# A change to a kernel

A Trainium2 kernel in Tile for eight cores. Each change is traced through the code before it is run; then its result is given, and at the end why.

## The inputs

From the reference program:

~~~python
D_MODEL = 2048
BATCH = 1
SEQ = 256
DEPTH = 1
HEAD_DIM = D_MODEL // 16
FOX_HEADS = 6
SWA_HEADS = 6
SWA_KV_HEADS = 2
MEM_HEADS = 4
MEM_LEN = 256
WINDOW = 128
Q_BLOCK = 128
D_FF = 5632
EPS = 1e-6
NEG_INF = -1e30
FOX_W = FOX_HEADS * HEAD_DIM
SWA_Q_W = SWA_HEADS * HEAD_DIM
SWA_KV_W = SWA_KV_HEADS * HEAD_DIM
MEM_W = MEM_HEADS * HEAD_DIM
MIX_WIDTH = FOX_W + SWA_Q_W + MEM_W
IN_SPLITS = [FOX_W, FOX_W, FOX_W, FOX_HEADS, SWA_Q_W, SWA_KV_W, SWA_KV_W, MEM_W]
IN_WIDTH = int(sum(IN_SPLITS))
IN_CUTS = [int(c) for c in np.cumsum(IN_SPLITS)[:-1]]
kernel_name = "hybrid_fox_swa_memory_macaron"
_drawn_inputs = setup_float32
def setup_float32(seed: int = 0) -> dict:
    key = jax.random.key(0)
    ks = jax.random.split(key, 32)
    f32 = jnp.float32
    def w(k, shape, fan_in):
        return jax.random.normal(k, shape, f32) * (fan_in ** -0.5)
    def gain(k, shape):
        return 1.0 + 0.02 * jax.random.normal(k, shape, f32)
    L = DEPTH
    return {
        "x": jax.random.normal(ks[0], (BATCH, SEQ, D_MODEL), f32),
        "mem": jax.random.normal(ks[1], (BATCH, MEM_LEN, D_MODEL), f32),
        "ffn1_norm": gain(ks[2], (L, D_MODEL)),
        "ffn1_gate": w(ks[3], (L, D_MODEL, D_FF), D_MODEL),
        "ffn1_up": w(ks[4], (L, D_MODEL, D_FF), D_MODEL),
        "ffn1_down": w(ks[5], (L, D_FF, D_MODEL), D_FF),
        "mix_norm": gain(ks[6], (L, D_MODEL)),
        "mem_norm": gain(ks[7], (L, D_MODEL)),
        "w_in": w(ks[8], (L, D_MODEL, IN_WIDTH), D_MODEL),
        "forget_bias": jax.random.uniform(ks[9], (L, FOX_HEADS), f32, 1.0, 4.0),
        "w_mem_k": w(ks[10], (L, D_MODEL, MEM_W), D_MODEL),
        "w_mem_v": w(ks[11], (L, D_MODEL, MEM_W), D_MODEL),
        "fox_q_gain": gain(ks[12], (L, HEAD_DIM)),
        "fox_k_gain": gain(ks[13], (L, HEAD_DIM)),
        "swa_q_gain": gain(ks[14], (L, HEAD_DIM)),
        "swa_k_gain": gain(ks[15], (L, HEAD_DIM)),
        "swa_sinks": jax.random.normal(ks[16], (L, SWA_HEADS), f32),
        "mem_q_gain": gain(ks[17], (L, HEAD_DIM)),
        "mem_k_gain": gain(ks[18], (L, HEAD_DIM)),
        "w_out": w(ks[19], (L, MIX_WIDTH, D_MODEL), MIX_WIDTH),
        "ffn2_norm": gain(ks[20], (L, D_MODEL)),
        "ffn2_gate": w(ks[21], (L, D_MODEL, D_FF), D_MODEL),
        "ffn2_up": w(ks[22], (L, D_MODEL, D_FF), D_MODEL),
        "ffn2_down": w(ks[23], (L, D_FF, D_MODEL), D_FF),
    }
def setup_float32(seed=0):
    import zlib
    import numpy as np
    out = dict(_drawn_inputs(seed))
    spreads = {}
    factors = {'ffn1_norm': 6.214,
     'mix_norm': 6.513,
     'mem_norm': 8.0,
     'fox_q_gain': 8.0,
     'fox_k_gain': 8.0,
     'swa_q_gain': 8.0,
     'swa_k_gain': 8.0,
     'swa_sinks': 103.597,
     'mem_q_gain': 8.0,
     'mem_k_gain': 8.0,
     'ffn2_norm': 7.552}
    for name, (base, spread) in spreads.items():
        noise = np.random.default_rng([zlib.crc32(name.encode()), seed]).standard_normal(out[name].shape)
        drawn = base * np.exp(spread * noise) if base else spread * noise
        out[name] = __import__('jax').numpy.asarray(drawn.astype(out[name].dtype))
    for name, factor in factors.items():
        out[name] = (out[name] * factor).astype(out[name].dtype)
    return out
def setup_inputs():
    return {k: jnp.asarray(v).astype(jnp.bfloat16) for k, v in setup_float32(0).items()}
~~~

## The kernel

This version passes the check below. Parts that the changes do not touch are left out, as marked.

~~~python
import numpy as np
import ml_dtypes
from contextlib import ExitStack
from concourse import bass, mybir
AF = mybir.ActivationFunctionType
ALU = mybir.AluOpType
AX = mybir.AxisListType
f16 = mybir.dt.float16
bf16 = mybir.dt.bfloat16
f32 = mybir.dt.float32
G8 = [list(range(8))]
EPS = 1e-6
NEG = -1e30
AXES = ("core_a", "core_b", "hbm")
FC = 704
HS = 16.0
AHEAD = 760 * 1024
LNEXP = "natural_log_exp_and_others"
SILU = "silu_and_others"
def input_shard_spec():
    col = (None, None, AXES)
    return {
        "ffn1_gate": col, "ffn1_up": col, "ffn1_down": (None, AXES, None),
        "ffn2_gate": col, "ffn2_up": col, "ffn2_down": col,
        "w_out": col,
        "w_mem_k": (None, None, ("core_b", "hbm")),
        "w_mem_v": (None, None, ("core_b", "hbm")),
        "mem": (None, AXES, None),
        "mix_norm": (None, AXES),
        "ffn2_norm": (None, AXES),
    }
# ... lines 32 to 43 left out
TYPES = ("fq", "fk", "sq", "sk", "mq", "mk")
# ... lines 45 to 79 left out
def steps(pid, vals):
    e = vals[0]
    for c in range(1, 8):
        d = vals[c] - vals[c - 1]
        if d:
            e = (pid >= c) * d + e
    return e
def kernel(tc, ins, outs):
    nc = tc.nc
    out = outs[0]
    V, S, T, SY, PO = nc.vector, nc.scalar, nc.tensor, nc.sync, nc.gpsimd
# ... lines 91 to 103 left out
    with ExitStack() as es:
# ... lines 105 to 108 left out
        def bank(tag, shape, dt=f32, name=None):
            return pp.tile(shape, dt, tag=tag, name=name or tag)
        def t_(name, shape, dt=f32, tag=None):
            return sb.tile(shape, dt, tag=tag or name, name=name)
        loads = []
        def load(o, i, **kw):
            ld = SY.dma_start(out=o, in_=i, **kw)
            ahead = 0
            for prev, size in reversed(loads):
                ahead += size
                if ahead >= AHEAD + size:
                    tc.add_manual_dep(ld.ins, prev.ins.name, mybir.DependencyInfo(mybir.DependencyClass.Sync, mybir.DependencyReason.DATA), reason="load pacing")
                    break
            loads.append((ld, 2 * int(np.prod(o.shape))))
            return ld
        queue = []
        def pump(n, after):
            for i in range(n):
                if queue:
                    ld = queue.pop(0)()
                    if i == 0:
                        tc.add_manual_dep(ld.ins, after.ins.name, mybir.DependencyInfo(mybir.DependencyClass.Sync, mybir.DependencyReason.DATA), reason="loads behind the exchange")
        def rng(eng, e, lo, hi):
            return eng.snap(e).with_bounds(min_val=lo, max_val=hi) if not isinstance(e, int) else e
        def rstd_(o, i, n, bias=None):
            S.activation(o, i, AF.Ln, scale=1.0 / n, bias=bias if bias is not None else 0.0)
            S.activation(o, o, AF.Exp, scale=-0.5)
# ... lines 136 to 141 left out
        S.dma_start(out=grow1[:], in_=ins["ffn1_norm"][0].rearrange("(k p) -> k p", p=128))
        identb = t_("identb", [128, 128], bf16)
        S.dma_start(out=identb[:], in_=d_identb[:, :])
# ... lines 145 to 147 left out
        PO.dma_start(out=tab[:], in_=d_tab[bass.ds(pidp, 1), :, :].rearrange("c p n -> (c p) n"))
        ident32 = t_("ident32", [128, 128])
        PO.dma_start(out=ident32[:], in_=d_ident32[:, :])
        grow = t_("grow", [10, 128], bf16)
        PO.dma_start(out=grow[0:2], in_=ins["mix_norm"][0].rearrange("(k p) -> k p", p=128))
        PO.dma_start(out=grow[2:4], in_=ins["ffn2_norm"][0].rearrange("(k p) -> k p", p=128))
# ... lines 154 to 156 left out
        PO.dma_start(out=gmemb[:], in_=ins["mem_norm"][0].rearrange("(q p j) -> p q j", q=4, j=4))
        pos = t_("pos", [128, 2])
        PO.dma_start(out=pos[:], in_=d_pos[:, :])
        fbs = t_("fbs", [128, 12], bf16)
        PO.dma_start(out=fbs[:, 0:6], in_=ins["forget_bias"][0:1, :].to_broadcast([128, 6]))
        PO.dma_start(out=fbs[:, 6:12], in_=ins["swa_sinks"][0:1, :].to_broadcast([128, 6]))
        wgu, mix = {}, {}
        def load_x(tb, c0, c1):
            load(xs[tb][:, c0:c1], xv[:, tb, c0:c1])
        def gu_tiles(ffn, ci, ks):
            w = t_(f"wgu{ffn}_{ci}", [128, 4, 2 * FC], bf16, tag=f"wgu{ci}")
            mx = t_(f"wmx{ffn}_{ci}", [128, 4, 2, 64], bf16, tag=f"wmx{ci}")
            for n, k in enumerate(ks):
                wgu[ffn, k] = (w, n, mx)
            mix[ffn, ci] = (mx, w[:].rearrange("p k (a f) -> p k a f", a=2))
            return w
        def load_gu(ffn, ci, ks, hs=(0, 2)):
            w = wgu[ffn, ks[0]][0]
            for h in hs:
                for part, nm in enumerate(("gate", "up")):
                    src = ins[f"ffn{ffn}_{nm}"][0].rearrange("(k p) f -> p k f", p=128)
                    k0 = ks[h]
                    sl = src[:, k0:k0 + 2, :] if ks[1] - ks[0] == 1 else src[:, k0:k0 + 3:2, :]
                    load(w[:, h:h + 2, part * FC:(part + 1) * FC], sl)
        def mix_copy(ffn, ci, h):
            mx, wv_ = mix[ffn, ci]
            V.tensor_copy(mx[:, h:h + 2], wv_[:, h:h + 2, :, 640:704])
        CH1 = [[4 * c + i for i in range(4)] for c in range(4)]
        CH2 = [[0, 2, 4, 6], [8, 10, 12, 14], [1, 3, 5, 7], [9, 11, 13, 15]]
        for c in range(4):
            gu_tiles(1, c, CH1[c])
# ... lines 188 to 204 left out
        load(masks[:], d_mask[:, :].rearrange("p (a b) -> p a b", a=3))
        negut = t_("negut", [128, 2, 256], f16)
        load(negut[:], d_negu[:, :, :])
        xown = t_("xown", [128, 2, 256], bf16)
        load(xown[:], xv[:, :, bass.ds(pid * 256, 256)])
        w_in = ins["w_in"][0]
        wf = t_("wf", [128, 2, 6], bf16)
        load(wf[:], w_in[bass.ds(pid * 256, 256), 2304:2310].rearrange("(a p) f -> p a f", p=128))
        wd1 = []
        for dc in range(4):
            w = t_(f"wd1_{dc}", [128, 6, 512], bf16, tag=f"wd{dc}")
            cs = slice(dc * 512, dc * 512 + 512)
            load(w[:, 0:3, :], ins["ffn1_down"][0][0:384, cs].rearrange("(j p) d -> p j d", p=128))
            load(w[:, 3:5, :], ins["ffn1_down"][0][384:640, cs].rearrange("(j p) d -> p j d", p=128))
            load(w[0:64, 5, :], ins["ffn1_down"][0][640:704, cs])
            wd1.append(w)
        wi = w_in.rearrange("(k p) f -> p k f", p=128)
        wp = [t_(f"wp{b}", [128, 16, 256], bf16) for b in range(2)]
        for b, cols in enumerate((COL0, COL1)):
            off = rng(SY, steps(pid, cols), 0, 4102 - 256)
            for h in (0, 8):
                ld = lambda b=b, h=h, off=off: load(wp[b][:, h:h + 8, :], wi[:, h:h + 8, bass.ds(off, 256)])
                if b == 0:
                    ld()
                else:
                    queue.append(ld)
        wm = [t_(f"wm{n}", [128, 4, 4, 128], bf16) for n in range(2)]
        for n, nm in enumerate(("w_mem_k", "w_mem_v")):
            queue.append(lambda n=n, nm=nm: load(wm[n][:], ins[nm][0].rearrange("(q p j) f -> p q j f", q=4, j=4)))
        wo = t_("wo", [128, 16, 256], bf16)
        for h in (0, 8):
            queue.append(lambda h=h: load(wo[:, h:h + 8, :], ins["w_out"][0][128 * h:128 * h + 1024].rearrange("(k p) f -> p k f", p=128)))
        for c in range(4):
            gu_tiles(2, c, CH2[c])
        def late_loads():
            for c in range(4):
                ks = CH2[c]
                w = wgu[2, ks[0]][0]
                for h in (0, 2):
                    for part, nm in enumerate(("gate", "up")):
                        src = ins[f"ffn2_{nm}"][0].rearrange("(k p) f -> p k f", p=128)
                        queue.append(lambda w=w, h=h, part=part, src=src, k0=ks[h]: load(w[:, h:h + 2, part * FC:(part + 1) * FC], src[:, k0:k0 + 3:2, :]))
            src = ins["ffn2_down"][0].rearrange("(r f) d -> f r d", f=FC)
            w2 = [t_(f"wd2_{i}", [128, 12, 256], bf16, tag=f"wd{i}") for i in range(4)]
            n = 4
            slots = {(5, r): (0, r) for r in range(4)}
            for jj in range(5):
                for h in (0, 4):
                    i, o = divmod(n, 12)
                    queue.append(lambda i=i, o=o, jj=jj, h=h: load(w2[i][:, o:o + 4, :], src[128 * jj:128 * jj + 128, h:h + 4]))
                    for r in range(4):
                        slots[jj, h + r] = (i, o + r)
                    n += 4
            queue.append(lambda: load(w2[0][0:64, 0:4, :], src[640:704, 0:8:2]))
            queue.append(lambda: load(w2[0][64:128, 0:4, :], src[640:704, 1:8:2]))
            return lambda jj, r: w2[slots[jj, r][0]][:, slots[jj, r][1], :]
        onesb = t_("onesb", [128, 128], bf16)
        V.memset(onesb[:], 1.0)
        ones32 = t_("ones32", [128, 128])
        V.memset(ones32[:], 1.0)
        epst = t_("epst", [128, 1])
        V.memset(epst[:], EPS)
        mhalf = t_("mhalf", [128, 1])
        V.memset(mhalf[:], -0.5)
        sendq = [t_(f"sendq{h}", [128, 10, 128], f16) for h in range(2)]
        for h in range(2):
            PO.memset(sendq[h][:], 0.0)
        pw = bank("t0", [128, 128], f32, "pw")
        for i in range(34):
            T.matmul(pw[:], warm[:], warm[:], start=True, stop=True)
        ident16 = t_("ident16", [128, 128], f16)
        identr = t_("identr", [128, 128], bf16)
        PO.tensor_copy(ident16[:], identb[:])
        PO.tensor_scalar(identr[:], identb[:], 2.0 / HS, None, op0=ALU.mult)
        t18 = t_("t18", [128, 18])
# ... lines 280 to 284 left out
        def split16(dst, col, nm, E=PO):
            lo = t_(nm, [128, 1])
            E.tensor_scalar(dst[:, 0, :], ones32[:], col, None, op0=ALU.mult)
            E.tensor_tensor(lo[:], col, dst[:, 0, 0:1], op=ALU.subtract)
            E.tensor_scalar(dst[:, 1, :], ones32[:], lo[:], None, op0=ALU.mult)
        isq = t_("isq", [128, 2, 128], bf16)
        selc = t_("selc", [112, 128], bf16)
# ... lines 292 to 301 left out
        split16(lfs, tab[:, 40:41], "lfsw")
        S.preload_act_table_set(LNEXP)
        pg1 = bank("t1", [128, 16], bf16, "pg1")
        T.transpose(pg1[:], grow1[:], identb[0:16, 0:16])
        g1 = t_("g1", [128, 16])
# ... lines 307 to 309 left out
        def x_part(h, c):
            parts = ((0, 2, 0), (2, 4, 1)) if h == 0 and c == 0 else ((0, 4, 0),)
            for n, (a, b, act) in enumerate(parts):
                pt = bank(f"t{(n + c) % 2}", [128, b - a, 128], bf16, f"pt{h}{c}{a}")
                for i in range(a, b):
                    k = 4 * c + i
                    T.transpose(pt[:, i - a, :], xs[h][:, k * 128:(k + 1) * 128], identb[:])
                if act:
                    for i in range(a, b):
                        k = 4 * c + i
                        S.activation(xg1[h][:, k, :], pt[:, i - a, :], AF.Copy, scale=g1[:, k:k + 1])
                else:
                    ks = slice(4 * c + a, 4 * c + b)
                    V.tensor_tensor(xg1[h][:, ks, :], pt[:], g1[:, ks].unsqueeze(2).to_broadcast([128, b - a, 128]), op=ALU.mult)
        def x_square(h):
            for c in range(2):
                jk = t_(f"junk{h}{c}", [128, 1024], bf16, tag="mn")
                S.activation(jk[:], xs[h][:, c * 1024:(c + 1) * 1024], AF.Square, accum_out=ssqx[:, h, c:c + 1])
        def gu_banks(ffn):
            return [[bank(f"b{3 * h + i}", [128, 4, 128], f32, f"gu{ffn}_{h}_{i}") for i in range(3)] for h in range(2)]
        class GateUp:
            def __init__(self, ffn, banks, x):
                self.ffn, self.banks, self.x, self.fresh = ffn, banks, x, True
            def mm(self, n, k, last=False):
                w, i, mx = wgu[self.ffn, k]
                c0 = n % 2 * FC + n // 2 * 128
                lhs = w[:, i, c0:c0 + 128] if n < 10 else mx[:, i].rearrange("p a f -> p (a f)")
                T.matmul(self.banks[n // 4][:, n % 4, :], lhs, self.x(k), start=self.fresh and n % 4 == 0, stop=last, skip_group_check=True)
            def go(self, ks):
                for up in range(2):
                    for k in ks:
                        for n in range(up, 10, 2):
                            self.mm(n, k)
                        self.fresh = False
                for k in ks:
                    self.mm(10, k)
            def finish(self, ks, order, rbc, hl):
                pend = None
                for b in order:
# ... lines 349 to 351 left out
                    G = self.banks[b]
                    u = tp.tile([128, 2, 128], f16, tag="u16", name="u16")
                    t1 = tp.tile([128, 2, 128], f32, tag="t1", name="t1")
                    t2 = tp.tile([128, 2, 128], f16, tag="t2", name="t2")
                    S.activation(u[:], G[:, 1:4:2, :] if b < 2 else G[:, 1:3, :], AF.Copy, scale=1.0 / HS)
                    V.tensor_tensor(t1[:], G[:, 0:3:2, :], rbc.unsqueeze(1).to_broadcast([128, 2, 128]), op=ALU.mult)
                    if pend is not None:
                        yield pend[0], pend[1]()
                    if b < 2:
                        S.activation(t2[:], t1[:], AF.Silu)
                    else:
                        S.activation(t2[:, 0, :], t1[:, 0, :], AF.Silu)
                        S.activation(t2[64:128, 1, :], t1[0:64, 1, :], AF.Silu)
                    def mult(b=b, u=u, t2=t2):
                        if b < 2:
                            return V.tensor_tensor(hl[:, 2 * b:2 * b + 2, :], u[:], t2[:], op=ALU.mult)
                        V.tensor_tensor(hl[:, 4, :], u[:, 0, :], t2[:, 0, :], op=ALU.mult)
                        return V.tensor_tensor(hl[0:64, 5, :], u[64:128, 1, :], t2[64:128, 1, :], op=ALU.mult)
                    pend = (b, mult)
                yield pend[0], pend[1]()
        gu1 = [GateUp(1, b, lambda k, h=h: xg1[h][:, k, :]) for h, b in enumerate(gu_banks(1))]
        hl1 = [t_(f"hl1_{h}", [128, 6, 128], f16, tag=f"hl{h}") for h in range(2)]
        def pair(h, q):
            if h == 0:
                mix_copy(1, q // 2, 2 * (q % 2))
            gu1[h].go([2 * q, 2 * q + 1])
        tick = t_("tick", [1, 1])
        def bcast(cc, sem, o, i, then=0, **kw):
            inc = cc.remote_dma_broadcast_einops(o, i, remote_sem=cc.sems[sem], **kw)
            if then:
                pump(then, PO.memset(tick[:], 0.0))
            cc.wait_inc(cc.sems[sem], inc, acquire=[o])
        x_part(0, 0)
        pair(0, 0)
        x_part(1, 0)
# ... lines 387 to 402 left out
        pair(1, 3)
        ssm = t_("ssm", [128, 1])
        jkm = t_("jkm", [128, 512], bf16, tag="mn")
        S.activation(jkm[:], ms[:], AF.Square, accum_out=ssm[:])
        r32 = t_("r32", [128, 32], tag="warm")
        V.tensor_reduce(r32[:], ident32[:].rearrange("p (q r) -> p r q", q=4), axis=AX.X, op=ALU.add)
        same = t_("same", [128, 4, 32], tag="stgn")
        V.tensor_copy(same[:], r32[:].unsqueeze(1).to_broadcast([128, 4, 32]))
        ssx = t_("ssx", [128, 2])
        V.tensor_reduce(ssx[:], ssqx[:], axis=AX.X, op=ALU.add)
        rcx = t_("rcx", [128, 2])
        rstd_(rcx[:], ssx[:], 2048, epst[:])
        dg = t_("dg", [128, 2, 128], tag="k1")
        for tb in range(2):
            V.tensor_scalar(dg[:, tb, :], ident32[:], rcx[:, tb:tb + 1], None, op0=ALU.mult)
        pq = bank("t1", [128, 1], f32, "pq")
        T.matmul(pq[:], same[:].rearrange("p q r -> p (q r)"), ssm[:], start=True, stop=True)
        rcm = t_("rcm", [128, 1])
        rstd_(rcm[:], pq[:], 2048, epst[:])
        mn = t_("mn", [128, 512], f16)
        V.tensor_scalar(mn[:], ms[:], rcm[:], None, op0=ALU.mult)
        pair(0, 5)
        pb = bank("t0", [128, 256], f32, "pb")
        T.matmul(pb[:], ones32[:], dg[:].rearrange("p a b -> p (a b)"), start=True, stop=True)
        rbc1 = t_("rbc1", [128, 256])
        V.tensor_copy(rbc1[:], pb[:])
        pg = bank("t0", [128, 10], bf16, "pg")
        T.transpose(pg[:], grow[:], identb[0:10, 0:10])
        gt = t_("gt", [128, 10])
        V.tensor_copy(gt[:], pg[:])
        gmix8 = t_("gmix8", [128, 2])
        PO.tensor_scalar(gmix8[:], gt[:, 0:2], HS / 2, None, op0=ALU.mult)
        gf2 = gt[:, 2:4]
        gfx = t_("gfx", [128, 2])
        PO.tensor_scalar(gfx[:], gf2, HS / 2, None, op0=ALU.mult)
        hgt = t_("hgt", [128, 14])
# ... lines 439 to 446 left out
        PO.tensor_copy(mk0[:, 256:384], masks[:, 0, :])
        for n, m in enumerate((0, 2, 1, 0)):
            PO.tensor_scalar(mk1[:, n * 128:(n + 1) * 128], masks[:, m, :], tab[:, 37:38], None, op0=ALU.mult)
        pair(0, 6)
        S.preload_act_table_set(SILU)
        mix_copy(1, 3, 2)
        for _ in gu1[0].finish([14, 15], (0, 1, 2), rbc1[:, 0:128], hl1[0]):
            pass
        pm = bank("t1", [128, 4, 128], f16, "pm")
        for j in range(4):
            T.transpose(pm[:, j, :], mn[:, j::4], ident16[:])
        mtl = t_("mtl", [128, 4, 4, 32], f16, tag="k2")
        V.tensor_tensor(mtl[:], pm[:].rearrange("p j (q r) -> p j q r", q=4), gmemb[:].rearrange("p q j -> p j q").unsqueeze(3).to_broadcast([128, 4, 4, 32]), op=ALU.mult)
# ... lines 460 to 473 left out
        mixr = [t_(f"mixr{h}", [128, 8, 2, 128], f16, tag=("ms", "mn")[h]) for h in range(2)]
        hy = [t_(f"hy{h}", [128, 8, 2, 128], f16, tag=("xg1_0", "hy1")[h]) for h in range(2)]
        rv = hy
        stg2 = [t_(f"stg2_{h}", [8, 128]) for h in range(2)]
        mT = t_("mT", [128, 8, 4, 4, 32], f16)
        c1 = tc.collective(replica_groups=G8, shared_outs=[t[:] for p_ in (hx, stg, rq, mixr, hy) for t in p_] + [mT[:], stg2[0][:]], sems=15)
        cc = c1.__enter__()
        DB = (("t0", "t1", "b0", "b1"), ("b3", "b4", "b5", "b3"))
        def down_group(h, g):
            pd = bank(DB[h][g], [128, 4, 128], f32, f"pd{h}_{g}")
            ts = slice(h * 128, h * 128 + 128)
            for jj in range(6):
                m = 128 if jj < 5 else 64
                for d in range(4):
                    T.matmul(pd[:, d, :], wd1[g][0:m, jj, d * 128:(d + 1) * 128], hl1[h][0:m, jj, :], start=(jj == 0 and d == 0), stop=(jj == 5), skip_group_check=True)
            return V.tensor_tensor(snd[h][:, 4 * g:4 * g + 4, :], pd[:], rbc1[:, ts].unsqueeze(1).to_broadcast([128, 4, 128]), op=ALU.mult)
        x1 = t_("x1", [128, 2, 256])
        x1g = t_("x1g", [128, 2, 256], f16, tag="masks")
        xg2 = [t_(f"xg2_{h}", [128, 2, 128], f16) for h in range(2)]
        st1 = [t_(f"st1_{h}", [6, 2, 128]) for h in range(2)]
        def reduce_x1(h, tag):
            ts = slice(h * 128, h * 128 + 128)
            pd = bank(tag, [128, 2, 128], f32, f"pr{h}")
            pdf = pd[:].rearrange("p a t -> p (a t)")
            for d in range(2):
                T.matmul(pd[:, d, :], xown[:, h, d * 128:(d + 1) * 128], identr[:], start=(d == 0), stop=False, skip_group_check=True)
            for R in range(8):
                T.matmul(pdf, ident16[:], rv[h][:, R].rearrange("p a t -> p (a t)"), start=False, stop=(R == 7), skip_group_check=True)
            V.tensor_tensor(xg2[h][:], pd[:], gmix8[:].unsqueeze(2).to_broadcast([128, 2, 128]), op=ALU.mult)
            bcast(cc, 2 + h, hx[h][:], xg2[h][:], repeat="R p a t -> S p R a t")
            sq = tp.tile([128, 2, 128], bf16, tag="sq1", name="sq1")
            S.activation(sq[:], pd[:], AF.Square, scale=HS / 2)
            return sq, pd
        def stats_x1(h, stag, sq, pd, then=0):
            ts = slice(h * 128, h * 128 + 128)
            pst = bank(stag, [6, 2, 128], f32, f"pst{h}")
            for d in range(2):
                T.matmul(pst[:, 0, :], onesb[:, 0:6], sq[:, d, :], start=(d == 0), stop=False, skip_group_check=True)
            for d in range(2):
                T.matmul(pst[:, 1, :], wf[:, d, :], xg2[h][:, d, :], start=False, stop=(d == 1), skip_group_check=True)
            V.tensor_copy(st1[h][:], pst[:])
            bcast(cc, 4 + h, stg[h][:], st1[h][:], then=then, repeat="R p a t -> S (R p) a t")
            S.activation(x1[:, :, ts], pd[:], AF.Copy, scale=HS / 2)
            for d in range(2):
                S.activation(x1g[:, d, ts], pd[:, d, :], AF.Copy, scale=gfx[:, d:d + 1])
        e0 = rng(V, steps(pidv, DST0), 0, 6)
        e1 = [rng(V, steps(pidv, [x[a] for x in DST1]), 0, 7) for a in range(2)]
        class Proj:
            def __init__(self, h, tags, ftag):
                self.h = h
                self.pj = [bank(tags[b], [128, 2, 128], f32, f"pj{h}_{b}") for b in range(2)]
                self.pF = bank(ftag, [128, 4, 128], f32, f"pF{h}")
                self.sq = t_(f"sqp{h}", [128, 4, 128], bf16, tag="sqp")
                for b in range(2):
                    w = t_(f"stgn{h}{b}", [48, 128], tag="stgn")
                    V.tensor_scalar(w[:], stg[h][:, 0, :], ccol[:, b, 0:1], ccol[:, b, 1:2], op0=ALU.mult, op1=ALU.add)
                    V.tensor_copy(stgb[0:48, b, :], w[:])
                    V.tensor_tensor(stgb[64:112, b, :], w[:], stgb[0:48, b, :], op=ALU.subtract)
            def mms(self, b, a):
                for k in range(16):
                    T.matmul(self.pj[b][:, a, :], wp[b][:, k, a * 128:(a + 1) * 128], hx[self.h][:, k // 2, k % 2, :], start=(a == 0 and k == 0), stop=(k == 15), skip_group_check=True)
                if a:
                    S.activation(self.sq[:, 2 * b:2 * b + 2, :], self.pj[b][:], AF.Square)
            def norm(self, b):
                pF, sq, pj = self.pF, self.sq, self.pj[b]
                fac = t_(f"fac{self.h}{b}", [128, 2, 128], tag="fac")
                T.matmul(pF[:, 2 * b:2 * b + 2, :], selc[:], stgb[:, b, :].unsqueeze(1).to_broadcast([112, 2, 128]), start=(b == 0), stop=False, skip_group_check=True)
                T.matmul(pF[:, 2 * b:2 * b + 2, :].rearrange("p a t -> p (a t)"), isq[:, b, :], sq[:, 2 * b:2 * b + 2, :].rearrange("p a t -> p (a t)"), start=False, stop=True, skip_group_check=True)
                rstd_(fac[:], pF[:, 2 * b:2 * b + 2, :], 128)
                if b == 0:
                    return V.scalar_tensor_tensor(sendq[self.h][:, bass.ds(e0, 2), :], pj[:], hg[:, 0:1], fac[:], op0=ALU.mult, op1=ALU.mult)
                for a in range(2):
                    dst = sendq[self.h][:, bass.ds(e1[a], 3), :][:, 0:3:2, :]
                    r = V.scalar_tensor_tensor(dst, pj[:, a:a + 1, :].to_broadcast([128, 2, 128]), hg[:, 1:2], fac[:, a:a + 1, :].to_broadcast([128, 2, 128]), op0=ALU.mult, op1=ALU.mult)
                return r
        def gates(h, tag):
            pc = bank(tag, [128, 2], f32, f"pc{h}")
            T.matmul(pc[:, 0:1], stg[h][:, 0, :], tab[0:48, 46:47], start=True, stop=False, skip_group_check=True)
            T.matmul(pc[:, 1:2], stg[h][:, 1, :], tab[0:48, 45:46], start=False, stop=True, skip_group_check=True)
            rc = t_(f"rc{h}", [128, 1])
            z = t_(f"z{h}", [128, 3])
            rstd_(rc[:], pc[:, 0:1], 2048, epst[:])
            S.activation(z[:, 0:1], pc[:, 1:2], AF.Identity, scale=rc[:], bias=sel[:, 0:1])
            S.activation(z[:, 1:2], z[:, 0:1], AF.Abs)
            S.activation(z[:, 1:2], z[:, 1:2], AF.Exp, scale=-1.0)
            S.activation(z[:, 1:2], z[:, 1:2], AF.Ln, bias=1.0)
            S.activation(z[:, 0:1], z[:, 0:1], AF.Relu, scale=-1.0)
            V.tensor_tensor(z[:, 0:1], z[:, 0:1], z[:, 1:2], op=ALU.add)
            V.tensor_scalar(z[:, 0:1], z[:, 0:1], tab[:, 38:39], tab[:, 39:40], op0=ALU.mult, op1=ALU.add)
            split16(lfb[h], z[:, 0:1], f"lf{h}", V)
# ... lines 564 to 567 left out
        def mem_k():
            nonlocal pmk, sqm
            pmk = bank("t0", [128, 256], f32, "pmk")
            for k in range(16):
                T.matmul(pmk[:], wm[0][:, k // 4, k % 4, :], mT[:, :, k % 4, k // 4, :], start=(k == 0), stop=(k == 15))
            sqm = t_("sqm", [128, 256], bf16)
            S.activation(sqm[:], pmk[:], AF.Square)
        def mem_kn():
            psm = bank("t1", [128, 256], f32, "psm")
            T.matmul(psm[:], onesb[:], sqm[:], start=True, stop=True)
            rm = t_("rm", [128, 256], tag="k1")
            rstd_(rm[:], psm[:], 128, epst[:])
            V.scalar_tensor_tensor(kk1[0][:, 1:3, :].rearrange("p a t -> p (a t)"), pmk[:], gt[:, 9:10], rm[:], op0=ALU.mult, op1=ALU.mult)
            V.tensor_copy(kk1[1][:, 1, :], kk1[0][:, 2, :])
        def mem_vp():
            nonlocal pmv, mvT
            pmv = bank("b0", [128, 256], f32, "pmv")
            for k in range(16):
                T.matmul(pmv[:], wm[1][:, k // 4, k % 4, :], mT[:, :, k % 4, k // 4, :], start=(k == 0), stop=(k == 15))
            mvT = t_("mvT", [128, 256], f16)
            S.activation(mvT[:], pmv[:], AF.Copy)
        def mem_v():
            pmt = bank("b1", [128, 2, 128], f16, "pmt")
            for mb in range(2):
                T.transpose(pmt[:, mb, :], mvT[:, mb * 128:(mb + 1) * 128], ident16[:])
            V.tensor_copy(vt[0][:, 2:4, :], pmt[:])
            V.tensor_copy(vt[1][:, 2, :], pmt[:, 1, :])
# ... lines 595 to 602 left out
        def flat(t):
            return t[:].rearrange("p a t -> p (a t)")
        sc, pr, ptp, pT = {}, {}, {}, {}
        def prior(h, tag):
            w0 = 128 + 128 * h
            s = bank(tag, [128, w0 + 256], f32, f"sc{h}")
            sc[h] = s
            o = 128 * h
            T.matmul(s[:, 0:w0], identb[:], mk0[:, o:o + w0], start=True, stop=False, skip_group_check=True)
            T.matmul(s[:, w0:w0 + 256], identb[:], mk1[:, 256 * h:256 * h + 256], start=False, stop=False, skip_group_check=True)
            for hl in range(2):
                T.matmul(s[:, w0:w0 + 256], lfs[:, hl, :], negut[:, 0, :], start=False, stop=False, skip_group_check=True)
                T.matmul(s[:, w0 + 128:w0 + 256], lfs[:, hl, :], negut[:, 1, 128:256], start=False, stop=False, skip_group_check=True)
        def decay0(h):
            s = sc[h]
            for hl in range(2):
                for tb in range(h + 1):
                    T.matmul(s[:, 128 * tb:128 * (h + 1)], lfb[tb][:, hl, :], negut[:, tb, 128 * tb:128 * (h + 1)], start=False, stop=False, skip_group_check=True)
        def scores(h, vtag):
            w0 = 128 + 128 * h
            s = sc[h]
            q = flat(rq[h])
            V.tensor_copy(kk1[h][:, 0, :], rq[h][:, 0, :])
            for tb in range(h + 1):
                T.matmul(s[:, 128 * tb:128 * tb + 128], q[:, bass.ds(iA0, 128)], flat(rq[tb])[:, bass.ds(iK0, 128)], start=False, stop=True, skip_group_check=True)
            k_lo = flat(kk1[0])[:, bass.ds(m1, 128)]
            k_hi = flat(kk1[0])[:, bass.ds(m2, 128)] if h == 0 else flat(kk1[1])[:, bass.ds(m1, 128)]
            for n, kk in enumerate((k_lo, k_hi)):
                T.matmul(s[:, w0 + 128 * n:w0 + 128 * n + 128], q[:, bass.ds(iA1, 128)], kk, start=False, stop=True, skip_group_check=True)
            pv = bank(vtag, [128, 2, 128], f16, f"pv{h}")
            T.transpose(pv[:, 0, :], q[:, bass.ds(iV0, 128)], ident16[:])
            T.transpose(pv[:, 1, :], rq[h][:, 1, :], ident16[:])
            mx = t_(f"mx{h}", [128, 2])
            nm = t_(f"nm{h}", [128, 2])
            e = t_(f"es{h}", [128, 2])
            pr[h] = t_(f"pr{h}", [128, w0 + 256], f16)
            rs = t_(f"rs{h}", [128, 2])
            parts = (slice(0, w0), slice(w0, w0 + 256))
            for n, sl in enumerate(parts):
                V.tensor_reduce(mx[:, n:n + 1], s[:, sl], axis=AX.X, op=ALU.max)
                V.scalar_tensor_tensor(nm[:, n:n + 1], mx[:, n:n + 1], -1.0, nsink[:, h, n:n + 1], op0=ALU.mult, op1=ALU.min)
            V.tensor_copy(vt[h][:, 0:2, :], pv[:])
            for n, sl in enumerate(parts):
                S.activation(pr[h][:, sl], s[:, sl], AF.Exp, bias=nm[:, n:n + 1], accum_out=rs[:, n:n + 1])
                S.activation(e[:, n:n + 1], sink[:, h, n:n + 1], AF.Exp, bias=nm[:, n:n + 1])
            for n, sl in enumerate(parts):
                V.tensor_tensor(rs[:, n:n + 1], rs[:, n:n + 1], e[:, n:n + 1], op=ALU.add)
                V.reciprocal(rs[:, n:n + 1], rs[:, n:n + 1])
                V.tensor_scalar(pr[h][:, sl], pr[h][:, sl], rs[:, n:n + 1], None, op0=ALU.mult)
        oT = [t_(f"oT{h}", [128, 2, 128], f16) for h in range(2)]
        def attend_t(h, ttag):
            n = 3 + h
            pt = bank(ttag, [128, n, 128], f16, f"ptp{h}")
            for i in range(n):
                T.transpose(pt[:, i, :], pr[h][:, i * 128:(i + 1) * 128], ident16[:])
            w = t_(f"pT{h}", [128, n, 128], f16)
            V.tensor_copy(w[:], pt[:])
            pT[h] = w
        def attend(h, otag):
            n, w = 3 + h, pT[h]
            po = bank(otag, [128, 2, 128], f32, f"po{h}")
            for tb in range(h + 1):
                T.matmul(po[:, 0, :], vt[tb][:, 0, :], w[:, tb, :], start=(tb == 0), stop=(tb == h), skip_group_check=True)
            v_lo = flat(vt[0])[:, bass.ds(v2, 128)]
            v_hi = flat(vt[0])[:, bass.ds(v3, 128)] if h == 0 else flat(vt[1])[:, bass.ds(v2, 128)]
            T.matmul(po[:, 1, :], v_lo, w[:, h + 1, :], start=False, stop=False, skip_group_check=True)
            T.matmul(po[:, 1, :], v_hi, w[:, h + 2, :], start=False, stop=True, skip_group_check=True)
            return S.activation(oT[h][:], po[:], AF.Copy)
        def kmap(s, R):
            swa = SWA0[R] if s == 0 else SWA1[R]
            if swa is not None:
                return 6 + swa
            return R if s == 0 else 12 + R
        x2 = t_("x2", [128, 2, 256])
        xg3 = [t_(f"xg3_{h}", [128, 2, 128], f16) for h in range(2)]
        st2 = [t_(f"st2_{h}", [1, 128]) for h in range(2)]
        rbc2 = [t_(f"rbc2_{h}", [128, 128]) for h in range(2)]
        rc2 = [t_(f"rc2_{h}", [128, 1]) for h in range(2)]
        def outproj(h, cc, mixr, hy, sem):
            ts = slice(h * 128, h * 128 + 128)
            py = bank("t0", [128, 2, 128], f32, f"py{h}")
            for d in range(2):
                for s in range(2):
                    for R in range(8):
                        T.matmul(py[:, d, :], wo[:, kmap(s, R), d * 128:(d + 1) * 128], mixr[:, R, s, :], start=(d == 0 and s == 0 and R == 0), stop=(s == 1 and R == 7), skip_group_check=True)
            for d in range(2):
                V.scalar_tensor_tensor(xg3[h][:, d, :], py[:, d, :], gf2[:, d:d + 1], x1g[:, d, ts], op0=ALU.mult, op1=ALU.add)
            bcast(cc, sem, hy[:], xg3[h][:], then=(0, 100)[h], repeat="R p a t -> S p R a t")
            V.tensor_tensor(x2[:, :, ts], py[:], x1[:, :, ts], op=ALU.add)
            sq = tp.tile([128, 2, 128], bf16, tag="sq1", name="sq2")
            S.activation(sq[:], x2[:, :, ts], AF.Square)
            return sq
        def stats_x2(h, cc, stg2, sem, sq):
            pst = bank("t1", [1, 128], f32, f"pst2_{h}")
            for d in range(2):
                T.matmul(pst[:], onesb[:, 0:1], sq[:, d, :], start=(d == 0), stop=(d == 1))
            V.tensor_copy(st2[h][:], pst[:])
            bcast(cc, sem, stg2[:], st2[h][:], repeat="R p t -> S (R p) t")
        def rstd2(h, stg2):
            pb2 = bank("t1", [128, 132], f32, f"pb2_{h}")
            T.matmul(pb2[:, 128:129], stg2[:], ones32[0:8, 0:1], start=True, stop=True, skip_group_check=True)
            V.tensor_scalar(rc2[h][:], pb2[:, 128:129], 1.0 / 2048, EPS, op0=ALU.mult, op1=ALU.add)
            PO.tensor_tensor(rc2[h][:], rc2[h][:], mhalf[:], op=ALU.pow)
            dg2 = t_(f"dg2_{h}", [128, 128], tag="stgn")
            V.tensor_scalar(dg2[:], ident32[:], rc2[h][:], None, op0=ALU.mult)
            V.tensor_scalar(rc2[h][:], rc2[h][:], HS / 2, None, op0=ALU.mult)
            return pb2, dg2
        def rbc2_(h, pb2, dg2):
            T.matmul(pb2[:, 0:128], ones32[:], dg2[:], start=True, stop=True, skip_group_check=True)
            V.tensor_copy(rbc2[h][:], pb2[:, 0:128])
        x2T = [t_(f"x2T{h}", [128, 256], tag=f"k{h + 1}") for h in range(2)]
        def x2_t(h):
            px = bank(f"t{h}", [128, 256], f32, f"px{h}")
            for d in range(2):
                T.matmul(px[:, d * 128:(d + 1) * 128], x2[:, d, h * 128:(h + 1) * 128], ident32[:], start=(d == 0), stop=(d == 1), skip_group_check=True)
            S.activation(x2T[h][:], px[:], AF.Copy)
        late_wd2 = late_loads()
        for g in range(4):
            down_group(0, g)
        bcast(cc, 0, rv[0][:], snd[0][:], then=2, rearrange="R p (S a) t -> S p R a t")
        pair(1, 5)
        pair(1, 6)
        rA = reduce_x1(0, "t0")
        last = gu1[1].finish([14, 15], (0, 1, 2), rbc1[:, 128:256], hl1[1])
        next(last)
        stats_x1(0, "t1", *rA)
        bcast(cc, 14, mT[:].rearrange("p r j q m -> p r (j q m)"), mtl[:].rearrange("p j q m -> p (j q m)"), then=3, repeat="R p f -> S p R f")
        for _ in last:
            pass
        S.preload_act_table_set(LNEXP)
        pA = Proj(0, ("b0", "b1"), "b2")
        pA.mms(0, 0)
# ... lines 735 to 738 left out
        pA.norm(1)
        bcast(cc, 6, rq[0][:], sendq[0][:, 0:8], then=7, rearrange="R p S t -> S p R t")
        gates(0, "t1")
        mem_k()
        prior(0, "b2")
        mem_kn()
        mem_vp()
        decay0(0)
        scores(0, "t0")
        down_group(1, 0)
        mem_v()
        down_group(1, 1)
        down_group(1, 2)
        attend_t(0, "t1")
        attend(0, "t0")
        bcast(cc, 8, mixr[0][:], oT[0][:], repeat="R p s t -> S p R s t")
        down_group(1, 3)
        bcast(cc, 1, rv[1][:], snd[1][:], then=1, rearrange="R p (S a) t -> S p R a t")
        sq = outproj(0, cc, mixr[0], hy[0], 10)
        rB = reduce_x1(1, "b3")
        stats_x1(1, "t1", *rB, then=4)
        for c in range(2):
            mix_copy(2, c, 0)
            mix_copy(2, c, 2)
        stats_x2(0, cc, stg2[0], 12, sq)
        pB = Proj(1, ("b4", "b5"), "b3")
        pB.mms(0, 0)
        pB.mms(0, 1)
        pB.mms(1, 0)
        pB.norm(0)
        pB.mms(1, 1)
        x2_t(0)
        pB.norm(1)
        bcast(cc, 7, rq[1][:], sendq[1][:, 0:8], then=3, rearrange="R p S t -> S p R t")
        gates(1, "t1")
        gu2 = [GateUp(2, b, lambda k, h=h: hy[h][:, k // 2, k % 2, :]) for h, b in enumerate(gu_banks(2))]
        hh = [t_(f"hh{h}", [128, 6, 128], f16, tag=f"hl{h}") for h in range(2)]
        ha = [[t_(f"ha{h}_{b}", [128, 8, 2, 128], f16, tag=((("ms", "mn")[h], f"wp{h}", f"wm{h}"))[b]) for b in range(3)] for h in range(2)]
        og = [t_(f"og{h}", [128, 8, 256], bf16, tag=f"hx{h}") for h in range(2)]
        def last2(h, cc):
            for b, _ in gu2[h].finish(CH2[3], (2, 0, 1), rbc2[h][:], hh[h]):
                bcast(cc, 4 * h + b, ha[h][b][:], hh[h][:, 2 * b:2 * b + 2, :], repeat="R p j t -> S p R j t")
        def pair_rows(h):
            S.activation(ha[h][2][64:128, 0:8:2, 1, :], ha[h][2][0:64, 1:8:2, 1, :], AF.Copy)
        for h in range(2):
            PO.memset(hh[h][64:128, 5, :], 0.0)
        prior(1, "b3")
        gu2[0].go(CH2[0])
        decay0(1)
        scores(1, "b5")
        gu2[0].go(CH2[1][:3])
        mix_copy(2, 2, 0)
        mix_copy(2, 2, 2)
        attend_t(1, "b4")
        r2 = rstd2(0, stg2[0])
        gu2[0].go(CH2[1][3:])
        attend(1, "b5")
        bcast(cc, 9, mixr[1][:], oT[1][:], then=3, repeat="R p s t -> S p R s t")
        gu2[0].go(CH2[2])
        rbc2_(0, *r2)
        sq = outproj(1, cc, mixr[1], hy[1], 11)
        S.preload_act_table_set(SILU)
        c1.__exit__(None, None, None)
        c3 = tc.collective(replica_groups=G8, shared_outs=[o[:] for h in range(2) for o in (*ha[h], og[h])] + [stg2[1][:]], sems=10, stream="second")
        cc = c3.__enter__()
        mix_copy(2, 3, 0)
        mix_copy(2, 3, 2)
        last2(0, cc)
        gu2[1].go(CH2[0])
        stats_x2(1, cc, stg2[1], 9, sq)
        x2_t(1)
        gu2[1].go(CH2[1])
        r2 = rstd2(1, stg2[1])
        pair_rows(0)
        gu2[1].go(CH2[2])
        rbc2_(1, *r2)
        last2(1, cc)
        ob = [t_(f"ob{h}", [128, 256], bf16, tag=("sqm", "mvT")[h]) for h in range(2)]
        def down2(h, cc):
            pe = bank(f"t{h}", [128, 256], f32, f"pe{h}")
            for jj in (4, 5, 0, 1, 2, 3):
                for r in range(8 if jj < 5 else 4):
                    lhs = ha[h][jj // 2][:, r if jj < 5 else 2 * r, jj % 2, :]
                    T.matmul(pe[:], lhs, late_wd2(jj, r), start=(jj == 4 and r == 0), stop=(jj == 3 and r == 7), skip_group_check=True)
            V.scalar_tensor_tensor(ob[h][:], pe[:], rc2[h][:], x2T[h][:], op0=ALU.mult, op1=ALU.add)
            for q in range(1 + h):
                ps = slice(64 * q, 64 * q + 64) if h else slice(0, 128)
                bcast(cc, 4 * h + 3 + q, og[h][ps], ob[h][ps], repeat="R p f -> S p R f")
                SY.dma_start(out=out[0, h * 128 + ps.start:h * 128 + ps.stop, :].rearrange("p (r d) -> p r d", r=8), in_=og[h][ps])
        down2(0, cc)
        pair_rows(1)
        down2(1, cc)
        c3.__exit__(None, None, None)
~~~

## The check

Each version is built for the chip and then run in the instruction-level simulator with its race detector on. The run must end, and the outputs must be finite and agree with the reference within bounds. A version can fail by a data race, a semaphore race, a deadlock, NaN or inf, wrong values, a read of memory that it has not written, or a refusal by the build. The simulator fills memory that was never written with NaN and refuses most reads of bytes that still belong to an earlier tile. Tile gives a tile its slot at its first write; tiles of one tag take their slots in the order in which the code first writes them, while other ready work may be reordered; a deadlock over slots is found when the kernel is built.

## Change 1, to the kernel above

~~~diff
--- before.py
+++ after.py
@@ -214,6 +214,7 @@
         for dc in range(4):
             w = t_(f"wd1_{dc}", [128, 6, 512], bf16, tag=f"wd{dc}")
             cs = slice(dc * 512, dc * 512 + 512)
+            PO.memset(w[64:128, 5, :], 0.0)
             load(w[:, 0:3, :], ins["ffn1_down"][0][0:384, cs].rearrange("(j p) d -> p j d", p=128))
             load(w[:, 3:5, :], ins["ffn1_down"][0][384:640, cs].rearrange("(j p) d -> p j d", p=128))
             load(w[0:64, 5, :], ins["ffn1_down"][0][640:704, cs])
@@ -260,6 +261,8 @@
             return lambda jj, r: w2[slots[jj, r][0]][:, slots[jj, r][1], :]
         onesb = t_("onesb", [128, 128], bf16)
         V.memset(onesb[:], 1.0)
+        onesh = t_("onesh", [128, 128], f16)
+        V.memset(onesh[:], 1.0)
         ones32 = t_("ones32", [128, 128])
         V.memset(ones32[:], 1.0)
         epst = t_("epst", [128, 1])
@@ -371,6 +374,8 @@
                 yield pend[0], pend[1]()
         gu1 = [GateUp(1, b, lambda k, h=h: xg1[h][:, k, :]) for h, b in enumerate(gu_banks(1))]
         hl1 = [t_(f"hl1_{h}", [128, 6, 128], f16, tag=f"hl{h}") for h in range(2)]
+        for h in range(2):
+            PO.memset(hl1[h][64:128, 5, :], 0.0)
         def pair(h, q):
             if h == 0:
                 mix_copy(1, q // 2, 2 * (q % 2))
@@ -412,9 +417,9 @@
         V.tensor_reduce(ssx[:], ssqx[:], axis=AX.X, op=ALU.add)
         rcx = t_("rcx", [128, 2])
         rstd_(rcx[:], ssx[:], 2048, epst[:])
-        dg = t_("dg", [128, 2, 128], tag="k1")
+        dg = t_("dg", [128, 2, 128], f16, tag="k1")
         for tb in range(2):
-            V.tensor_scalar(dg[:, tb, :], ident32[:], rcx[:, tb:tb + 1], None, op0=ALU.mult)
+            V.tensor_scalar(dg[:, tb, :], ident16[:], rcx[:, tb:tb + 1], None, op0=ALU.mult)
         pq = bank("t1", [128, 1], f32, "pq")
         T.matmul(pq[:], same[:].rearrange("p q r -> p (q r)"), ssm[:], start=True, stop=True)
         rcm = t_("rcm", [128, 1])
@@ -423,7 +428,7 @@
         V.tensor_scalar(mn[:], ms[:], rcm[:], None, op0=ALU.mult)
         pair(0, 5)
         pb = bank("t0", [128, 256], f32, "pb")
-        T.matmul(pb[:], ones32[:], dg[:].rearrange("p a b -> p (a b)"), start=True, stop=True)
+        T.matmul(pb[:], onesh[:], dg[:].rearrange("p a b -> p (a b)"), start=True, stop=True)
         rbc1 = t_("rbc1", [128, 256])
         V.tensor_copy(rbc1[:], pb[:])
         pg = bank("t0", [128, 10], bf16, "pg")
@@ -483,9 +488,8 @@
             pd = bank(DB[h][g], [128, 4, 128], f32, f"pd{h}_{g}")
             ts = slice(h * 128, h * 128 + 128)
             for jj in range(6):
-                m = 128 if jj < 5 else 64
                 for d in range(4):
-                    T.matmul(pd[:, d, :], wd1[g][0:m, jj, d * 128:(d + 1) * 128], hl1[h][0:m, jj, :], start=(jj == 0 and d == 0), stop=(jj == 5), skip_group_check=True)
+                    T.matmul(pd[:, d, :], wd1[g][:, jj, d * 128:(d + 1) * 128], hl1[h][:, jj, :], start=(jj == 0 and d == 0), stop=(jj == 5), skip_group_check=True)
             return V.tensor_tensor(snd[h][:, 4 * g:4 * g + 4, :], pd[:], rbc1[:, ts].unsqueeze(1).to_broadcast([128, 4, 128]), op=ALU.mult)
         x1 = t_("x1", [128, 2, 256])
         x1g = t_("x1g", [128, 2, 256], f16, tag="masks")
@@ -673,7 +677,7 @@
             if swa is not None:
                 return 6 + swa
             return R if s == 0 else 12 + R
-        x2 = t_("x2", [128, 2, 256])
+        x2 = t_("x2", [128, 2, 256], f16)
         xg3 = [t_(f"xg3_{h}", [128, 2, 128], f16) for h in range(2)]
         st2 = [t_(f"st2_{h}", [1, 128]) for h in range(2)]
         rbc2 = [t_(f"rbc2_{h}", [128, 128]) for h in range(2)]
@@ -703,18 +707,18 @@
             T.matmul(pb2[:, 128:129], stg2[:], ones32[0:8, 0:1], start=True, stop=True, skip_group_check=True)
             V.tensor_scalar(rc2[h][:], pb2[:, 128:129], 1.0 / 2048, EPS, op0=ALU.mult, op1=ALU.add)
             PO.tensor_tensor(rc2[h][:], rc2[h][:], mhalf[:], op=ALU.pow)
-            dg2 = t_(f"dg2_{h}", [128, 128], tag="stgn")
-            V.tensor_scalar(dg2[:], ident32[:], rc2[h][:], None, op0=ALU.mult)
+            dg2 = t_(f"dg2_{h}", [128, 128], f16, tag="stgn")
+            V.tensor_scalar(dg2[:], ident16[:], rc2[h][:], None, op0=ALU.mult)
             V.tensor_scalar(rc2[h][:], rc2[h][:], HS / 2, None, op0=ALU.mult)
             return pb2, dg2
         def rbc2_(h, pb2, dg2):
-            T.matmul(pb2[:, 0:128], ones32[:], dg2[:], start=True, stop=True, skip_group_check=True)
+            T.matmul(pb2[:, 0:128], onesh[:], dg2[:], start=True, stop=True, skip_group_check=True)
             V.tensor_copy(rbc2[h][:], pb2[:, 0:128])
         x2T = [t_(f"x2T{h}", [128, 256], tag=f"k{h + 1}") for h in range(2)]
         def x2_t(h):
-            px = bank(f"t{h}", [128, 256], f32, f"px{h}")
+            px = bank(f"t{h}", [128, 256], f16, f"px{h}")
             for d in range(2):
-                T.matmul(px[:, d * 128:(d + 1) * 128], x2[:, d, h * 128:(h + 1) * 128], ident32[:], start=(d == 0), stop=(d == 1), skip_group_check=True)
+                T.transpose(px[:, d * 128:(d + 1) * 128], x2[:, d, h * 128:(h + 1) * 128], ident16[:])
             S.activation(x2T[h][:], px[:], AF.Copy)
         late_wd2 = late_loads()
         for g in range(4):
@@ -748,30 +752,30 @@
         down_group(1, 0)
         mem_v()
         down_group(1, 1)
+        attend_t(0, "t1")
         down_group(1, 2)
-        attend_t(0, "t1")
         attend(0, "t0")
         bcast(cc, 8, mixr[0][:], oT[0][:], repeat="R p s t -> S p R s t")
         down_group(1, 3)
         bcast(cc, 1, rv[1][:], snd[1][:], then=1, rearrange="R p (S a) t -> S p R a t")
         sq = outproj(0, cc, mixr[0], hy[0], 10)
         rB = reduce_x1(1, "b3")
+        mix_copy(2, 0, 0)
+        mix_copy(2, 0, 2)
+        stats_x2(0, cc, stg2[0], 12, sq)
+        x2_t(0)
         stats_x1(1, "t1", *rB, then=4)
-        for c in range(2):
-            mix_copy(2, c, 0)
-            mix_copy(2, c, 2)
-        stats_x2(0, cc, stg2[0], 12, sq)
+        gu2 = [GateUp(2, b, lambda k, h=h: hy[h][:, k // 2, k % 2, :]) for h, b in enumerate(gu_banks(2))]
+        gu2[0].go(CH2[0][:2])
         pB = Proj(1, ("b4", "b5"), "b3")
         pB.mms(0, 0)
         pB.mms(0, 1)
         pB.mms(1, 0)
         pB.norm(0)
         pB.mms(1, 1)
-        x2_t(0)
         pB.norm(1)
         bcast(cc, 7, rq[1][:], sendq[1][:, 0:8], then=3, rearrange="R p S t -> S p R t")
         gates(1, "t1")
-        gu2 = [GateUp(2, b, lambda k, h=h: hy[h][:, k // 2, k % 2, :]) for h, b in enumerate(gu_banks(2))]
         hh = [t_(f"hh{h}", [128, 6, 128], f16, tag=f"hl{h}") for h in range(2)]
         ha = [[t_(f"ha{h}_{b}", [128, 8, 2, 128], f16, tag=((("ms", "mn")[h], f"wp{h}", f"wm{h}"))[b]) for b in range(3)] for h in range(2)]
         og = [t_(f"og{h}", [128, 8, 256], bf16, tag=f"hx{h}") for h in range(2)]
@@ -783,36 +787,40 @@
         for h in range(2):
             PO.memset(hh[h][64:128, 5, :], 0.0)
         prior(1, "b3")
-        gu2[0].go(CH2[0])
+        gu2[0].go(CH2[0][2:])
+        mix_copy(2, 1, 0)
+        mix_copy(2, 1, 2)
+        gu2[0].go(CH2[1][:1])
         decay0(1)
         scores(1, "b5")
-        gu2[0].go(CH2[1][:3])
+        gu2[0].go(CH2[1][1:])
         mix_copy(2, 2, 0)
         mix_copy(2, 2, 2)
+        gu2[0].go(CH2[2][:1])
         attend_t(1, "b4")
+        gu2[0].go(CH2[2][1:2])
         r2 = rstd2(0, stg2[0])
-        gu2[0].go(CH2[1][3:])
         attend(1, "b5")
         bcast(cc, 9, mixr[1][:], oT[1][:], then=3, repeat="R p s t -> S p R s t")
-        gu2[0].go(CH2[2])
+        gu2[0].go(CH2[2][2:])
         rbc2_(0, *r2)
         sq = outproj(1, cc, mixr[1], hy[1], 11)
-        S.preload_act_table_set(SILU)
         c1.__exit__(None, None, None)
         c3 = tc.collective(replica_groups=G8, shared_outs=[o[:] for h in range(2) for o in (*ha[h], og[h])] + [stg2[1][:]], sems=10, stream="second")
         cc = c3.__enter__()
+        S.preload_act_table_set(SILU)
         mix_copy(2, 3, 0)
         mix_copy(2, 3, 2)
         last2(0, cc)
         gu2[1].go(CH2[0])
         stats_x2(1, cc, stg2[1], 9, sq)
-        x2_t(1)
         gu2[1].go(CH2[1])
         r2 = rstd2(1, stg2[1])
-        pair_rows(0)
         gu2[1].go(CH2[2])
         rbc2_(1, *r2)
+        pair_rows(0)
         last2(1, cc)
+        x2_t(1)
         ob = [t_(f"ob{h}", [128, 256], bf16, tag=("sqm", "mvT")[h]) for h in range(2)]
         def down2(h, cc):
             pe = bank(f"t{h}", [128, 256], f32, f"pe{h}")
~~~

### Trace

1. Hunks in order.
 - wd1: `PO.memset(w[64:128, 5, :], 0.0)` on tags wd0..wd3.
 - New tile `onesh` [128,128] f16, memset to 1.0.
 - hl1: memset of rows 64:128 of plane 5, tags hl0, hl1.
 - `dg` becomes f16 (tag k1), made from ident16; the pb matmul (t0) uses onesh.
 - down_group contracts 128 rows at jj=5.
 - `x2` becomes f16.
 - `dg2` becomes f16 (tag stgn); rbc2_ uses onesh (t1).
 - x2_t uses T.transpose into f16 px (t0/t1).
 - attend_t(0) moves ahead of down_group(1, 2).
 - stats_x2(0) and x2_t(0) move ahead of stats_x1(1); the mix_copy calls split; gu2 is created earlier and runs two k before pB.
 - The gu2[0] slices are rearranged; the SILU preload moves into c3; pair_rows(0) and x2_t(1) move later.

2. Padded contraction: which rows does jj=5 now read, and who writes them? `wd1[g][:, jj, ...]` needs rows 0..127 of plane 5. Rows 0:64 come from `load(w[0:64, 5, :], ...)`, and rows 64:128 from the new memset over all 512 columns. For hl1, finish writes planes 0,1 (b=0), 2,3 (b=1), `hl[:, 4, :]`, then `hl[0:64, 5, :]`. Nothing printed overwrites rows 64:128 of plane 5, and the new loop zeroes them for h=0 and h=1. The extra products are 0 times 0, so no NaN enters. The memset and the DMA touch disjoint partitions of the tile. GpSimd writes SBUF only, starting at partition 64.

3. Does making those memsets the first writes upset the slots? The wd tiles come first under their tags in the printed lines; w2 is first written by queued loads. Six queue entries precede the 16 gate/up loads, and the printed pumps give 2+3+7+1+4+3+3=23 before `then=100`. So the earliest w2 load is number 23, inside the mixr[1] broadcast, after down_group(1, 3). The hh memsets take the hl tags after all down_group calls. No release is left behind its waiter.

4. Is f16 enough for dg and dg2? `rstd_(rcx[:], ssx[:], 2048, epst[:])` gives about 1 for x drawn from a unit normal. In dg2, rc2 is read before its multiply by HS/2, so it is 1/rms(x2), a normal f16 number for an x2 of tens. Each column of `onesh` times dg sums one nonzero and 127 zeros, so the error is one f16 rounding, about 2^-12. Both operands are f16 and PSUM is f32. `ident16` is written by PO early, from identb; onesh is memset beside onesb. The numbers hold.

5. Could x2 overflow f16? x1 is `pd` times HS/2, i.e. true scale. Gains near 6 to 8 on unit-variance projections put x1 and py at tens, far below 65504. x1g and xg3 already carry comparable data in f16. The final use is `ob = pe*rc2 + x2T`, rounded to bf16, whose 2^-9 covers the new rounding.

6. Is the transpose legal? px, x2 and ident16 are all f16. The PSUM page says a transpose writes its input dtype uncast, in 4-byte words, with correct addresses for unit step and even runs starting on word boundaries. Here runs are 128 elements at byte offsets 0 and 256. It also overwrites and clears bits bank-wide; d=1 clearing bits after d=0 leaves the data. ScalarE then reads f16 PSUM, which is allowed.

7. Tags t0 and t1 after the moves. For t0: po0, py0, px0 (now earlier), py1, pe0. Each one's readers precede the next write in code: py0 is read by xg3 and x2 before px0. For t1: psm, ptp0, pst2_0, pst1, pc1, pb2_0, then pst2_1, pb2_1, px1, pe1. Between rstd2(0) and rbc2_(0) stand attend(1, "b5") and gu2 work on b0..b2, so pb2_0 is not displaced while live. Likewise rbc2_(1) ends pb2_1 before px1. There is no cycle.

8. Does early gu2[0] collide? Its banks are b0, b1, b2. Earlier users are pmv (read into mvT), pmt (into vt) and sc0 (read by the Exp); all those reads are in code before. pB takes b4, b5, b3. Then prior(1) uses b3, scores(1) b5, attend_t b4, attend b5. gu2[1] first writes b3..b5 only in c3. The interleaving shares no bank with the open group.

9. The start flags under slicing: go([0,2]) has k=0, up=0 with n=0,2,4,6,8; n=0,4,8 start banks 0,1,2. Then fresh=False inside the k loop. k=2 and the odd n follow without start, overwriting where bits are clear and adding later; n=10 lands in the third bank. Later slices [4,6], [8], [10,12,14], [1], [3], [5,7], then finish with CH2[3], cover 16 k once each. finish is partly left out, but its call is unchanged.

10. Are weights loaded before their new readers? Before stats_x1(1), 13 printed pumps minus 6 give 7 gate/up loads; c=0 needs 4, so mix_copy(2, 0, ·) is behind them. With then=4 the count is 11, and after rq[1] 14: c=1 needs 8 and c=2 needs 12. mix_copy(2, 1, ·) and go([8]) come at 14, as does mix_copy(2, 2, ·). The middle trip is fine too. The mx slices i=0,1 for go([0,2]) come from mix_copy(2, 0, 0).

11. Does gu2[0] read hy[0] before arrival? outproj(0) waits on sem 10 with acquire=[hy[0]], ahead in code. Does swapping sem 12 and sem 5 risk a cross-core wait? stats_x2(0) needs only sq from outproj(0), which every core reaches first; each broadcast keeps its own semaphore. The `sq1` tiles: two were already live; the older one is now consumed first.

12. pr[0] is made in scores(0), so attend_t(0) one group earlier only waits longer. k1 runs dg, rm, x2T0; rm's last reader is in mem_kn, before x2_t(0). mtl was sent well before x2T1 takes k2. pair_rows(0) follows the ha[0][2] wait in last2(0) and still precedes down2(0). The SILU preload precedes last2's Silu; sq in outproj(1) is Square, before it.

13. Space: onesh adds 256 bytes, x2 gives back 1024; shared tags keep their maximum.

14. No fault was found. The riskiest new access is the read of rows 64:128 in down_group, closed by `PO.memset(hl1[h][64:128, 5, :], 0.0)` and its wd1 twin; next is early gu2[0], closed by the sem 10 acquire. The remaining doubt is in unseen lines and collective ordering. The forecast is that the version will pass.

Verdict before the run: it passes the check (chance of passing: 87 in 100).

### Result

The version passed the check.

## Why change 1 passed

A near version read memory that it had not written, or went out of bounds:

~~~text
concourse.bass_interp.WorkerFailure: Worker process crashed during simulation: 1 (exit code 1), 7 (exit code 1)
Worker 1 raised RuntimeError: Attempt to read data for sbuf tensor wgu2_1_211 (id: 41) accessed memory that's potentially conflicting with
- wgu1_1_140 (line 112, id: 19)
(The other workers' errors are in this exception's `raised`, and on stderr.)
~~~

From that version to this one:

~~~diff
--- before.py
+++ after.py
@@ -761,7 +761,6 @@
         sq = outproj(0, cc, mixr[0], hy[0], 10)
         rB = reduce_x1(1, "b3")
-        for c in range(2):
-            mix_copy(2, c, 0)
-            mix_copy(2, c, 2)
+        mix_copy(2, 0, 0)
+        mix_copy(2, 0, 2)
         stats_x2(0, cc, stg2[0], 12, sq)
         x2_t(0)
@@ -790,4 +789,6 @@
         prior(1, "b3")
         gu2[0].go(CH2[0][2:])
+        mix_copy(2, 1, 0)
+        mix_copy(2, 1, 2)
         gu2[0].go(CH2[1][:1])
         decay0(1)
~~~

The weak place is the early second feed-forward work, because its weights are loaded only when `pump` pops the queue. A reader placed ahead of the pop in the code has no write to follow.

Printed pumps before `stats_x1(1, "t1", *rB, then=4)` are 2+3+7+1 = 13. Six entries (wp, wm, wo) stand first, so 7 gate/up loads are issued. Each chunk takes four, in the order gate and up for h=0, then gate and up for h=2. Chunk 0 is whole; chunk 1 lacks its last load, the `up` part of `w[:, 2:4]`.

The near version ran `mix_copy(2, c, 2)` for c=1 there. It reads `wv_[:, h:h + 2, :, 640:704]`, both parts. The message says a read of wgu2_1 meets bytes of wgu1_1, the earlier tile of tag wgu1; it names no instruction, but the two versions differ only in the copies of chunk 1, and of these only `mix_copy(2, 1, 2)` reads the part that is not yet loaded.

This version copies only chunk 0 there, needing 4 of 7 loads. It puts `mix_copy(2, 1, 0)` and `mix_copy(2, 1, 2)` after `then=4` and the `then=3` of `bcast(cc, 7, ...)`, at 14 loads where 8 are needed. The refusal rule comes from the check's text and the message, the counts from the code.

The trace in hindsight. The forecast was right. Step 10 decided it: 13 − 6 = 7, then 11, then 14 loads, against needs of 4, 8 and 12, all recounted. It did not say that 7 falls one short for chunk 1 ahead of `stats_x1`, which is the near version's fault, and step 14 ranked the padded contraction as riskiest instead. Step 9 leaned on the partly left-out `finish`; the load counts lean on the printed pumps, with a few left-out lines before `pA.norm(1)`. The run settles the value doubts (f16 diagonals, f16 `x2`, zero padding) and the slot and collective ordering for the simulator only; a chip was not run.

To carry over. When readers of weights loaded from a deferred queue are moved, count the loads popped before the reader's new place in the code, down to the last part of the chunk it reads.
